# A change to a kernel

A Trainium2 kernel in raw Bass. Each change is traced through the code before it is run; then its result is given, and at the end why.

## The inputs

From the reference program:

~~~python
D_MODEL = 1024
BATCH = 1
SEQ = 512
DEPTH = 1
GRID_W = 64
PLE_DIM = 256
ATT_HEADS = 8
ATT_KV_HEADS = 2
HEAD_DIM = 128
Q_BLOCK = 128
ROPE_THETA = 10000.0
DN_HEADS = 8
DN_DK = 128
DN_DV = 128
CONV_K = 5
CHUNK = 64
EPS = 1e-6
ATT_W = ATT_HEADS * HEAD_DIM
KV_W = ATT_KV_HEADS * HEAD_DIM
DN_KW = DN_HEADS * DN_DK
DN_VW = DN_HEADS * DN_DV
IN_SIZES = (ATT_W, KV_W, KV_W, ATT_W,
            DN_KW, DN_KW, DN_VW, 2 * DN_HEADS, 2 * DN_HEADS, DN_VW,
            D_MODEL, D_MODEL)
IN_W = ATT_W + 2 * KV_W + ATT_W + 2 * DN_KW + DN_VW + 4 * DN_HEADS + DN_VW + 2 * D_MODEL
DEPTH_2 = 2
N_MIXERS = 2
SB_HEADS = 16
SB_HEAD_DIM = D_MODEL // SB_HEADS
DIFF_HEADS = 8
DIFF_HEAD_DIM = D_MODEL // (2 * DIFF_HEADS)
DIFF_V_DIM = 2 * DIFF_HEAD_DIM
ROPE_THETA_2 = 500000.0
ROT_DIM = DIFF_HEAD_DIM // 4
D_FF = -(-8 * D_MODEL // (3 * 256)) * 256
NEG_INF = -1e30
N_SB = (DEPTH_2 + 1) // 2
N_DIFF = DEPTH_2 // 2
_drawn_inputs = setup_inputs
def setup_inputs(seed=0):
    out = dict(first_inputs(seed))
    for name, value in second_inputs(seed + 1).items():
        if name != "x":
            out[name + "_2"] = value
    return out
def setup_inputs(seed=0):
    import zlib
    import numpy as np
    out = dict(_drawn_inputs(seed))
    spreads = {}
    factors = {'q_norm': 8.0,
     'k_norm': 8.0,
     'dn_norm': 3.491,
     'norm_post': 3.733,
     'ple_norm': 4.334,
     'attn_norm_2': 4.256,
     'q_norm_2': 8.0,
     'k_norm_2': 8.0,
     'lambda_q1_2': 4.366,
     'lambda_k1_2': 3.401,
     'lambda_q2_2': 3.251,
     'lambda_k2_2': 8.0,
     'sub_norm_2': 146.119,
     'ffn_norm_2': 4.393}
    for name, (base, spread) in spreads.items():
        noise = np.random.default_rng([zlib.crc32(name.encode()), seed]).standard_normal(out[name].shape)
        drawn = base * np.exp(spread * noise) if base else spread * noise
        out[name] = __import__('jax').numpy.asarray(drawn.astype(out[name].dtype))
    for name, factor in factors.items():
        out[name] = (out[name] * factor).astype(out[name].dtype)
    return out
~~~

## The kernel

This version passes the check below. Parts that the changes do not touch are left out, as marked.

~~~python
import math
from contextlib import ExitStack
import numpy as np
import concourse.bass as bass
from concourse import mybir
F32 = mybir.dt.float32
F32R = mybir.dt.float32r
I32 = mybir.dt.int32
ALU = mybir.AluOpType
ACT = mybir.ActivationFunctionType
AX_X = mybir.AxisListType.X
S = 512
# ... lines 13 to 26 left out
for _n, _w in (("norm_pre", 8), ("norm_post", 8), ("ple_norm", 8), ("attn0", 8), ("attn1", 8), ("ffn0", 8),
               ("ffn1", 8), ("q_norm", 1), ("k_norm", 1), ("dn_norm", 1), ("sub_norm", 1), ("q2", 1), ("k2", 1),
               ("q2r", 1), ("k2r", 1), ("sgn2", 1),
# ... lines 30 to 34 left out
PE_B, DV_B, AC_B, PO_B = 0.86, 0.69, 0.62, 1.25
# ... lines 36 to 46 left out
        self.kind, self.key, self.n = kind, key, n
# ... lines 48 to 52 left out
        self.held, self.before, self.i = [False] * n, [None] * n, -1
# ... lines 54 to 62 left out
class Banks:
# ... lines 64 to 77 left out
    def give(self, u):
        self.held[u.slot] = False
        self.free_at[u.slot] = self.order.bank_free[u.b] = self.order.now
class Operand:
    def __init__(self, sem, hi, lo):
        self.sem, self.hi, self.lo = sem, hi, lo
        self.ready, self.seen, self.t = {}, set(), {}
class Order:
    def __init__(self):
        self.steps, self.at, self.count = [], {}, {}
        self.clock = {"PE": 0.0, "DV": 0.0, "AC": 0.0, "PO": 0.0, "DMA": 0.0}
# ... lines 89 to 91 left out
        self.now, self.margin, self.block = 0.0, MARGIN, 0
        self.pair_done, self.n_pair_marks, self.pair_t = {}, 0, {}
    def behind(self, *steps):
        self.now = max([self.now] + [s.t for s in steps if s])
    def due(self, t):
        return self.forced or t <= self.clock["PE"] - self.margin
    def add(self, kind, *key, cost=(), after=0.0, u=None):
        n = self.count[kind] = self.count.get(kind, 0) + 1
        st = Step(kind, key, n)
        self.steps.append(st)
        self.at[(kind,) + key] = st
        t = max(self.now, after)
        if u:
            st.u, t = u, max(t, u.t)
        if cost and cost[0][0] == "PE" and self.aside != (kind not in ("mul", "tok")):
            self.aside = not self.aside
            self.clock["PE"] += CHANGE
        for q, c in cost:
            t = self.clock[q] = max(self.clock[q], t + (HOP if cost[0][0] != "PE" or t > self.now else 0.0)) + c
        self.now = st.t = t
        return st
    def main(self, kind, *key, cost=(), after=0.0, u=None):
        self.now = self.clock["PE"]
# ... lines 115 to 117 left out
    def advance(self, lane):
        n = len(self.steps)
        self.now = max(lane[1], 0.0)
# ... lines 121 to 126 left out
        lane[1] = self.now
# ... lines 128 to 167 left out
def arrange(o, n_pairs):
    main = Banks(o, [0, 1])
    def split(p, parts=range(4), half=None):
        if p >= n_pairs:
            return
        for a in parts:
# ... lines 174 to 176 left out
            if half != 0:
                o.pair_t[p] = o.main("w_lo", p, a, cost=[("DV", DV_B)], after=o.at["w_hi", p, a].t).t
# ... lines 179 to 246 left out
    def low(op, k, kind, *key, then=None):
        t_hi = o.now
        def run():
            st = o.main(kind, *key, cost=[("DV", DV_B)], after=t_hi)
            op.ready[k], op.t[k] = (kind, st.n), st.t
            if then:
                then(st)
        o.later.append(run)
    h = Operand("h_lo", "hh", "hl")
    side = list(range(2, 8))
    ring = Banks(o, side[0:3])
    obank = Banks(o, [side[5]], told=False)
    def banked(kind, *key, cost, hold=False, bank=None):
        u = (bank or ring).take()
        st = o.add(kind, *key, cost=cost, u=u)
        if not hold:
            (bank or ring).give(u)
        return st
    o.main("start")
    o.main("norm_sq", cost=[("AC", 5.0), ("DV", 0.7)])
    split(0)
    u = ring.take()
    o.main("norm", cost=[("PE", 0.9), ("AC", 6.0), ("DV", 6.0)], u=u)
    ring.give(u)
    for k in range(KT):
        h.ready[k] = ("h_lo", k + 1)
    rope_tmp, q_slots = Slots(1), Slots(2)
    def rope_lane(key, u):
        yield "AC"
        while not rope_tmp.ready():
            yield "AC"
        i, old = rope_tmp.take()
        o.behind(old)
# ... lines 280 to 286 stand in the diff
        while not ring.ready():
            yield "PE"
        banked("ar_ss", key, cost=[("PE", PE_B), ("AC", AC_B), ("AC", AC_B)])
        o.behind(turned)
        yield "DV"
        o.add("ar_rot", key, cost=[("DV", DV_B), ("PO", PO_B)])
        yield "DV"
        iq, q_old = None, None
        if key[0] == "q":
            while not q_slots.ready():
                yield "DV"
            iq, q_old = q_slots.take()
            o.behind(q_old)
        st = o.add("ar_out", key, cost=[("DV", DV_B), ("DV", DV_B)])
        st.iq, st.q_old = iq, q_old
        rope_tmp.give(i, st)
    def a_rope(key):
        def done(u):
            u.t = o.clock["PE"]
            o.spawn("rope", rope_lane(key, u))
        return done
    def v_done(tb, u):
        st = o.main("av_out", tb, cost=[("AC" if tb % 2 else "DV", 0.4)])
        st.u = u
        main.give(u)
    kbanks = Banks(o, [side[3], side[4]])
    gemm2(h, [a_rope("k0"), a_rope("k1")], kbanks)
    gemm_tok(h, v_done)
    o.until(lambda: kbanks.ready(2))
    obank_att, scan_bank = Banks(o, [side[3]]), Banks(o, [side[4]])
    u, u2 = obank_att.take(), scan_bank.take()
    st = o.main("gate_mm", cost=[("PE", 5.6), ("DV", 1.2), ("PE", 0.4)], u=u)
    st.u2 = u2
# ... lines 320 to 331 left out
    o.add("g_row", cost=[("DMA", 2.0)])
    t_row = o.now
    for d in range(2):
        o.now = t_row
        o.add("g_ld", 0, d, cost=[("DMA", 3.0)])
# ... lines 337 to 340 left out
    def att_lane(hd):
# ... lines 342 to 345 left out
        for qb in range(5):
# ... lines 347 to 356 left out
            t = max(o.now, o.at["at_n", hd, qb - 1].t) if qb else o.now
            if qb:
                banked("at_t", hd, qb - 1, cost=[("PE", 0.45), ("AC" if qb % 2 else "DV", DV_B)])
                o.now = t
            if qb < 4:
                banked("at_s", hd, qb, cost=[("PE", PE_B), ("DV", DV_B), ("AC", AC_B)]).iq = iq
# ... lines 363 to 372 left out
        st = o.add("at_m", hd, cost=[("DV", DV_B)])
        st.u, st.i = uo, o.at["az_out", hd].i
        ua_outs[st.i] += 1
        st.out_n = ua_outs[st.i]
        obank_att.give(uo)
        ua_slots.give(st.i, st)
    def silu_lane(kind, hd, u, i, old):
# ... lines 380 to 384 left out
        st = o.add(kind + "_out", hd, cost=[("DV", DV_B)])
        st.u, st.i = u, i
# ... lines 387 to 401 left out
    def conv_lane(i, ip, t_in):
        hd, what = i % 8, "qkv"[i // 8]
# ... lines 404 to 409 left out
        for j in range(5):
            st = o.add("cv_t", i, j, cost=[("DV", 0.8 if j else 0.5)], after=t_in)
# ... lines 412 to 419 left out
        st = o.add("cv_act", i, cost=[("DV", DV_B)])
        st.ia, st.ip, st.lane, st.lane_n = ia, ip, lane, sigs[lane]
# ... lines 422 to 435 left out
        st = o.add("cv_sq", i, cost=[("AC", AC_B)])
        st.ia, st.ip = ia, ip
# ... lines 438 to 442 left out
        if what == "q" and hd:
            o.behind(o.at["pr_kk", hd - 1])
        st = banked("cv_r", i, cost=[("PE", PE_B), ("AC", AC_B), ("AC", AC_B)])
        st.ip = ip
        yield "DV"
        st = o.add("cv_n", i, cost=[("DV", DV_B)])
        st.ia, st.ip, st.hd, st.what = ia, ip, hd, what
        st.keep = kept[hd] if what == "k" else None
        pads.give(ip, st)
        acc.give(ia, st)
        if what == "k":
            yield "PE"
            while not ring.ready():
                yield "PE"
            st = banked("tr_k", hd, cost=[("PE", 0.45), ("AC", AC_B)])
            st.keep = kept[hd]
    def prep_lane(hd):
        while ("cv_n", 8 + hd) not in o.at or ("cv_n", hd) not in o.at:
            yield
        while not work.ready():
            yield
        _, w_old = work.take()
        ikeep, k_old = kept[hd]
        o.behind(w_old, o.at["cv_n", hd], o.at["cv_n", 8 + hd])
        def add(kind, *key, cost, ring_=True, hold=False):
            st = banked(kind, *key, cost=cost, hold=hold) if ring_ else o.add(kind, *key, cost=cost)
            st.hd, st.keep, st.k_old, st.w_old = hd, ikeep, k_old, w_old
            return st
        for d in range(2):
            o.behind(o.at["g_ld", hd, d])
            yield "DV"
# ... lines 474 to 480 stand in the diff
            yield "PE"
        while not ring.ready(2):
            yield "PE"
        st = add("pr_kk", hd, cost=[("PE", 1.7), ("DV", 2 * DV_B), ("DV", 8 * DV_S), ("DV", 1.0)], hold=True)
        st.u2 = ring.take()
        ring.give(st.u)
        ring.give(st.u2)
        yield
        add("lv_0", hd, cost=[("PO", 0.8), ("PO", 0.8), ("DV", 0.4), ("DV", 0.3)], ring_=False)
        for s in range(1, 5):
            yield "PE"
            while not ring.ready():
                yield "PE"
            add("lv_m", hd, s, cost=[("PE", 0.35), ("AC", 0.4)]).s = s
            yield "PE"
            while not ring.ready():
                yield "PE"
            add("lv_x", hd, s, cost=[("PE", 0.35), ("DV", 0.4), ("DV", 0.35)]).s = s
        add("lv_e", hd, cost=[("AC", 1.2), ("DV", 0.8)], ring_=False)
        yield "PE"
        while not ring.ready():
            yield "PE"
        add("lv_p1", hd, cost=[("PE", 0.25), ("AC", 0.3)])
        yield "PE"
        while not ring.ready(2):
            yield "PE"
        st = add("lv_p2", hd, cost=[("PE", 0.3), ("DV", 1.2)], hold=True)
        st.u2 = ring.take()
        ring.give(st.u)
        ring.give(st.u2)
        yield "PE"
# ... lines 512 to 517 left out
        st = add("lv_q2", hd, cost=[("PE", 0.25), ("DV", 0.5)])
        work.give(0, st)
    def scan_lane(hd):
# ... lines 521 to 525 left out
        def add(kind, s, cost, banked_=True):
            st = banked(kind, hd, s, cost=cost, bank=scan_bank) if banked_ else o.add(kind, hd, s, cost=cost)
            st.hd, st.s, st.keep, st.ou = hd, s, ikeep, ou
            return st
        for s in range(4):
            if s < 3:
                add("sc_kd", s, [("PO", 1.3)], False)
                o.now -= 1.3
# ... lines 534 to 536 left out
            t = o.now
            add("sc_v", s, [("PE", 0.43), ("AC", 0.72)])
            if s > 0:
                t, o.now = o.now, t
                st = add("sc_oq", s, [("PE", 0.43)], False)
                st.first, first, o.now = first, False, max(t, o.now)
            yield "PE"
            t = o.now
            if s < 3:
                add("sc_s", s, [("PE", 0.43), ("DV", 2 * DV_S)])
            t, o.now = o.now, t
            st = add("sc_o", s, [("PE", 0.43)], False)
            st.first, first, o.now = first, False, max(t, o.now)
# ... lines 550 to 553 left out
    def out_lane(hd, ikeep, ou):
        keep.give(ikeep, scan_last[hd])
        yield "AC"
        st = o.add("on_a", hd, cost=[("AC", AC_B), ("AC", AC_B)])
        st.u = ou
# ... lines 559 to 563 left out
        st = banked("on_b", hd, cost=[("PE", PE_B), ("AC", AC_B), ("AC", AC_B), ("DV", DV_B), ("DV", DV_B)])
        dz_slots.give(hd % 2, st)
    o.margin = MARGIN_1
    for hd in range(8):
# ... lines 568 to 587 left out
    def load_lane():
# ... lines 589 to 591 left out
        o.now += 2.0
        for which in ("ya", "yd"):
            for k in range(KT):
# ... lines 595 to 598 left out
                st = o.add("re_ld", which, k, cost=[("DMA", 1.5)])
                st.i, st.old = i, old
                o.spawn("halv", half_lane(which, k, st))
                yield
    def half_lane(which, k, ld):
        o.now = max(o.now, ld.t + 1.5)
        yield "AC"
        st = o.add("re_hi", which, k, cost=[("AC", AC_B)])
        st.i, st.ld = ld.i, ld
        yield "DV"
        st = o.add("re_lo", which, k, cost=[("DV", DV_B)])
        st.i = ld.i
        op = ya if which == "ya" else yd
        op.ready[k], op.t[k] = ("re_lo", st.n), st.t
        stage_slots.give(ld.i, st)
    def gate_lane(which, m, u):
        if which == "att" and m == 1:
# ... lines 616 to 618 left out
        if which == "att" and m == 3:
# ... lines 620 to 622 left out
        if which == "att" and m == 4:
# ... lines 624 to 626 left out
            o.now += 2.0
        for j in range(3):
            yield "AC"
            st = o.add("gt_sig", which, m, j, cost=[("AC", AC_B)], after=u.t)
# ... lines 631 to 633 left out
    def gate_done(which, m):
        def done(u):
            u.t = o.clock["PE"]
            o.spawn("gate", gate_lane(which, m, u))
        return done
    o.spawn("load", load_lane())
    for which in ("att", "dn"):
        for m in range(KT):
            gemm(h, KT, gate_done(which, m))
    mix = Operand("mix_lo", "mix_h", "mix_l")
    def ya_done(m):
        def done(u):
            st = o.main("ya_out", m, cost=[("DV", DV_B)])
# ... lines 647 to 649 left out
    def yd_done(m):
        def done(u):
            st = o.main("yd_out", m, cost=[("DV", DV_B), ("DV", DV_B), ("AC", AC_B)])
# ... lines 653 to 673 left out
        st = o.main("sq", name, k, cost=[("AC", AC_B)])
        st.src, st.k, st.name, st.first, st.i, st.adder = src, k, name, n == 0, n % 2, None
        st.old, st.last = s["free"][n % 2], s["add"] or ("sq", st.n)
# ... lines 677 to 685 left out
        st = o.main("rstd", name, cost=[("PE", PE_B), ("AC", AC_B), ("AC", AC_B)])
        st.u, st.name, st.last, st.tail = banks.take(), name, sums[name]["add"], sums[name]["tail"]
        banks.give(st.u)
        return st
    def y_done(m):
        def done(u):
            st = o.main("y_out", m, cost=[("DV", DV_B)])
# ... lines 693 to 707 left out
    def r1_lane():
        for k in range(KT + 1):
            if k < KT:
                o.now = o.at["rstd", "y"].t
                o.add("r1", k, cost=[("DV", DV_B), ("DV", DV_B)])
            if k:
                o.now = max(o.now, o.at["r1_hi", k - 1].t)
                st = o.add("r1_lo", k - 1, cost=[("DV", DV_B)])
                h.ready[k - 1], h.t[k - 1] = ("r1_lo", st.n), st.t
            if k < KT:
                o.now = o.at["r1", k].t
# ... lines 719 to 725 left out
    def z_done(m):
        def done(u):
# ... lines 728 to 731 left out
            def run():
                st = o.main("z_out", m, cost=[("DV", DV_B)])
# ... lines 734 to 747 left out
        st = o.main("fd", name, k, cost=[("AC", AC_B)])
        st.k, st.name = k, name
# ... lines 750 to 754 left out
    def r2_lane():
        for k in range(KT + 1):
            if k < KT:
                o.now = o.at["rstd", "z"].t
                o.add("r2", k, cost=[("DV", DV_B), ("DV", DV_B)])
# ... lines 760 to 765 left out
            if k:
                o.now = o.at["fd", "attn0", k - 1].t
                st = o.add("fd_lo", "attn0", k - 1, cost=[("DV", DV_B)])
                h.ready[k - 1], h.t[k - 1] = ("fd_lo", st.n), st.t
                o.now = max(o.now, o.at["sq", "attn0", k - 1].t)
# ... lines 771 to 778 left out
        st = o.main("rs_col", layer, cost=[("PE", 0.4), ("AC", 0.3)])
        st.u = main.take()
# ... lines 781 to 787 left out
    def split_lane(name, op, k, ready):
        while not all(key in o.at for key in ready):
# ... lines 790 to 794 left out
        st = o.add("os_lo", name, k, cost=[("DV", DV_B)])
        op.ready[k], op.t[k] = ("os_lo", st.n), st.t
    def out_proj(op, name):
        def first_done(m):
            def f(u):
                st = o.main("xo", name, 0, m, cost=[("DV", DV_B)])
# ... lines 801 to 803 left out
        def done(m):
            def f(u):
                st = o.main("xo", name, 1, m, cost=[("DV", DV_B)])
# ... lines 807 to 817 left out
    def ffn(layer):
# ... lines 819 to 822 left out
        def g_done(k, half):
            def done(u):
# ... lines 825 to 827 left out
                st = o.main("f_g", layer, half, k, cost=[("DV", DV_B), ("AC", AC_B)])
# ... lines 829 to 832 left out
        def u_done(k, half):
            def done(u):
                i, old = pr.take()
                st = o.main("f_u", layer, half, k, cost=[("DV", DV_B), ("DV", DV_B), ("AC", AC_B)])
# ... lines 837 to 842 left out
        for half in range(2):
# ... lines 844 to 848 left out
            def d_done(m, half=half):
                def done(u):
                    st = o.main("xd", layer, half, m, cost=[("DV", DV_B)])
# ... lines 852 to 864 left out
    qk, su, sp, wt = Slots(3), [Slots(1), Slots(1)], Slots(3), Slots(2)
    pairs, obs = Banks(o, [side[0], side[2]]), Banks(o, [side[4], side[5]], told=False)
    qk_of = {}
    def stick_front(m):
# ... lines 869 to 871 left out
        for kb in (3, 2, 1, 0):
# ... lines 873 to 884 left out
            o.add("st_p", m, kb, cost=[("DV", 0.15 + 1.08 * f), ("PO", 0.8)])
            if kb == 0:
                qk.give(qk_of[m], o.at["st_z", m, 0])
    def stick_back(m):
# ... lines 889 to 892 left out
        for kb in (3, 2, 1, 0):
# ... lines 894 to 904 left out
            if kb:
                t = o.now
                last = o.add("st_su", m, kb, cost=[("PO", 0.8 + 2 * (f - 0.25))])
                o.now = t
# ... lines 909 to 920 left out
        st = o.add("st_out", m, cost=[("DV", 0.6)])
        st.u = uo
# ... lines 923 to 928 left out
    for m in range(KT):
        o.until(qk.ready)
        iqk, old = qk.take()
        def q_done(u, m=m, iqk=iqk, old=old):
            st = o.main("st_q", m, cost=[("DV", DV_B)])
            st.u, st.iqk, st.old = u, iqk, old
            u.home.give(u)
        def k_done(u, m=m, iqk=iqk, old=old):
            st = o.main("st_k", m, cost=[("DV", DV_B)])
            st.u, st.iqk = u, iqk
            u.home.give(u)
        def scale_first(u):
            o.until(lambda: ("sq_mm", "attn0", 7) in o.at)
            o.drain("r2")
            st = o.main("rstd", "attn0", cost=[("AC", AC_B), ("AC", AC_B)], after=o.at["sq_mm", "attn0", 7].t)
            st.u, st.name, st.tail, st.last = sums["attn0"]["u"], "attn0", None, None
            sum_bank.give(st.u)
            q_done(u)
        if m == 0:
            gemm2(h, [scale_first, k_done], pairs)
        else:
            gemm(h, KT, q_done)
            gemm(h, KT, k_done)
        qk_of[m] = iqk
        if m == 0:
            vproj(0)
    out_proj(oa, "ffn0")
    def trig_lane():
        o.add("trig_load")
        for _ in range(12):
            yield
        o.add("trig_a", cost=[("DV", 1.2)])
        for i in range(2):
            for j in range(4):
                o.add("trig_b", i, j, cost=[("DV", 0.9)])
                yield
        o.add("trig_c", cost=[("AC", 2.5)])
    o.spawn("trig", trig_lane())
    ffn(0)
    o.drain("trig")
    o.main("load_ln_exp")
    o.main("lambda", cost=[("DV", 1.0), ("AC", 0.6)])
    qk, rope_tmp = Slots(3), Slots(2)
    pp, at_slots = Slots(2), Slots(2)
    sbp, ring, obk = Banks(o, [side[0]]), Banks(o, [side[2], side[3], side[4]]), Banks(o, [side[5]])
    on_slot = Slots(1)
    qk_of = {}
    def rope2_lane(which, m, u, iqk, old):
        while not rope_tmp.ready():
            yield "DV"
        i, t_old = rope_tmp.take()
        o.behind(t_old)
# ... lines 981 to 987 stand in the diff
        while not ring.ready():
            yield "AC PE"
        banked("br_ss", which, m, cost=[("PE", PE_B), ("AC", AC_B), ("AC", AC_B)]).i = i
        o.behind(turned)
        yield "DV"
        o.add("br_rot", which, m, cost=[("DV", DV_B), ("PO", PO_B)]).i = i
        yield "DV"
        st = o.add("br_out", which, m, cost=[("DV", DV_B), ("DV", DV_B)])
        st.which, st.iqk, st.old, st.i = which, iqk, old, i
        rope_tmp.give(i, st)
    def score_lane(m):
        while ("br_out", "q", m) not in o.at or ("br_out", "k", m) not in o.at:
            yield
        iqk = qk_of[m]
        while not at_slots.ready():
            yield
        iat, at_old = at_slots.take()
        for qb in range(4):
            f = (qb + 1) / 4
            while not pp.ready() or not sbp.ready():
                yield "DV PE"
            ip, p_old = pp.take()
            o.now = 0.0
            o.behind(o.at["br_out", "q", m], o.at["br_out", "k", m], p_old)
            yield "DV PE"
            st = banked("df_s", m, qb, cost=[("PE", 0.25 + 0.86 * f), ("DV", 0.15 + 1.08 * f), ("AC", 0.25 + 0.42 * f),
                                             ("AC", 0.25 + 0.42 * f)], bank=sbp)
            st.iqk, st.ip, st.old = iqk, ip, p_old
            o.spawn(f"dft{m % 2}", mix_lane(m, qb, ip, iat, at_old, iqk))
            yield "DV"
    def mix_lane(m, qb, ip, iat, at_old, iqk):
        f = (qb + 1) / 4
        o.behind(o.at["df_s", m, qb])
        yield "DV"
        st = o.add("df_p", m, qb, cost=[("DV", 0.15), ("DV", 0.15), ("DV", 0.15 + 0.3 * f), ("DV", 0.15 + 0.54 * f)])
        st.ip = ip
        engine = "AC" if qb % 2 else "DV"
        yield engine + " PE"
        while not ring.ready():
            yield engine + " PE"
        st = banked("df_t", m, qb, cost=[("PE", 0.11 * (qb + 1)), (engine, 0.2 + 0.5 * f)])
        st.ip, st.iat, st.old = ip, iat, at_old
# ... lines 1030 to 1039 left out
        st = banked("df_o", m, cost=[("PE", 2.2), ("AC", AC_B), ("AC", AC_B)], bank=obk)
        st.iat, st.old = iat, on_old
# ... lines 1042 to 1047 left out
        st = o.add("df_out", m, cost=[("DV", DV_B)])
# ... lines 1049 to 1053 left out
    for m in range(KT):
# ... lines 1055 to 1057 left out
        for which in "qk":
            def done(u, which=which, m=m, iqk=iqk, old=old):
                u.t = o.clock["PE"]
                if not m and which == "q":
                    rstd("attn1", ring)
                o.spawn("rop" + which, rope2_lane(which, m, u, iqk, old))
# ... lines 1064 to 1068 left out
def build(nc, wstream, wba, consts, vecs, cossin, pos, xT, pT, outT):
# ... lines 1070 to 1074 left out
    with ctx:
# ... lines 1076 to 1078 left out
        def sem(name):
            if name not in named:
                named[name] = ctx.enter_context(nc.semaphore(name))
            return named[name]
# ... lines 1083 to 1101 left out
        st = sb("st", [128, 2, 2, 128])
# ... lines 1103 to 1147 left out
        for name, ids in (("oa", (34, 35, 36, 37)), ("ob", (20, 21, 22, 39))):
            HI[name + "_h"] = HI["hh"][0:4] + [R(i) for i in ids]
# ... lines 1150 to 1210 left out
            def wait_ge(self, s, n):
                if self.seen.get(id(s), 0) < n:
                    self.seen[id(s)] = n
                    self.engine.wait_ge(s, n)
        def sync(sp):
# ... lines 1216 to 1223 left out
            sp.dma_start(raw[:, 1, :], wstream[1]).then_inc(sem("ld_w1"), 16)
            for q in steps:
                if q.kind == "load":
                    p = q.key[0]
                    sp.wait_ge(sem("w_lo"), 4 * (p - 1))
                    sp.dma_start(raw[:, p % 2, :], wstream[p]).then_inc(sem(f"ld_w{p % 2}"), 16)
                elif q.kind == "at_m":
                    hd = q.key[0]
                    sp.wait_ge(drained[q.u.b], q.u.n)
                    sp.dma_start(spill[:, hd, :], ua[q.i]).then_inc(sem(f"ua_out{q.i}"), 16)
                elif q.kind == "ar_dma":
                    sp.wait_ge(drained[q.u.b], q.u.n)
                    t_, r_ = ar_tmp[0:2]
                    sp.dma_start(r_[0:128:2, :], t_[1:128:2, :]).then_inc(sem("ar_dma"), 16)
                    sp.dma_start(r_[1:128:2, :], t_[0:128:2, :]).then_inc(sem("ar_dma"), 16)
                elif q.kind == "g_row":
                    t = at["gate_t",].u
                    sp.wait_ge(drained[t.b], t.n)
                    sp.dma_start(g_rows, GS[0:16, 0, :]).then_inc(sem("g_row"), 16)
                elif q.kind == "g_ld":
                    hd, d = q.key
                    col = d * 8 + hd
                    if hd:
                        w = at["pr_g", hd - 1, d].n
                        sp.wait_ge(sem("pr_eg"), w)
                        sp.wait_ge(sem("pr_d"), w)
                    else:
                        sp.wait_ge(sem("g_row"), 16)
                    sp.dma_start(GS[:, d, :], g_rows[col:col + 1, :].to_broadcast([128, S])).then_inc(sem(f"g_ld{d}"), 16)
                elif q.kind == "br_dma":
                    if q.n == 1:
# ... lines 1255 to 1263 stand in the diff
                    sp.dma_start(spill2[:, hd, :], on_o).then_inc(sem("on_out"), 16)
                elif q.kind == "re_ld":
                    which, k = q.key
                    if q.n == 1:
                        for i in range(2):
                            sp.wait_ge(sem(f"ua_out{i}"), 64)
                        sp.wait_ge(sem("on_out"), 128)
                    if q.old:
                        sp.wait_ge(sem("re_lo"), q.old.n)
                    src = (spill if which == "ya" else spill2)[:, k, :]
                    sp.dma_start(stage_of[q.i], src).then_inc(sem(f"re_ld{q.i}"), 16)
                elif q.kind == "load_x":
                    sp.wait_ge(sem("mix_lo"), 8)
                    sp.dma_start(x[:, :, :], xT).then_inc(sem("ld_x4"), 16)
                elif q.kind == "load_p":
                    u = at["ya_out", 7].u
                    sp.wait_ge(drained[u.b], u.n)
                    sp.dma_start(pin, pT).then_inc(sem("ld_p"), 16)
                elif q.kind == "trig_load":
                    u = at["xo", "ffn0", 1, 7].u
                    sp.wait_ge(drained[u.b], u.n)
                    sp.dma_start(A(32).bitcast(I32), pos).then_inc(sem("ld_pos"), 16)
                elif q.kind == "store":
                    m = q.key[0]
                    u = at["xd", 1, 1, m].u
                    sp.wait_ge(drained[u.b], u.n)
                    sp.dma_start(outT[:, m, :], x[:, m, :]).then_inc(sem("stored"), 16)
            sp.wait_ge(sem("stored"), 128)
        def tensor(pe):
            w = Waits(pe)
            def mm(out, lhsT, rhs, start, stop):
# ... lines 1295 to 1698 left out
        def vector(dve):
# ... lines 1700 to 1711 left out
            for q in steps:
# ... lines 1713 to 1749 left out
                elif kind == "ar_rot":
                    w.wait_ge(sem("ar_dma"), 32 * q.n)
                    tt(ar_tmp[1], ar_tmp[1], sinA, ALU.mult).then_inc(sem("ar_sin"), 1)
                elif kind == "ar_out":
                    name = q.key[0]
                    t_, r_, rs = ar_tmp
                    w.wait_ge(sem("ar_cos"), at["ar_rot", name].n)
                    w.wait_ge(sem("ar_sin"), at["ar_rot", name].n)
                    tt(t_, t_, r_, ALU.add).then_inc(sem("ar_sum"), 1)
# ... lines 1759 to 1763 left out
                    tt(dst, t_, rs, ALU.mult).then_inc(sem("ar_out"), 1)
# ... lines 1765 to 1854 left out
                elif kind == "pr_g":
                    hd, d = q.key
                    col = d * 8 + hd
                    w.wait_ge(sem(f"g_ld{d}"), 16 * (hd + 1))
# ... lines 1859 to 1953 left out
                elif kind == "os_lo":
                    name, k = q.key
                    w.wait_ge(sem("os_hi"), q.n)
                    tt(HI[name + "_l"][k], o8[k], HI[name + "_h"][k].bitcast(F32), ALU.subtract).then_inc(sem("os_lo"), 1)
                elif kind == "re_lo":
                    which, k = q.key
                    w.wait_ge(sem("re_hi"), q.n)
                    tt(HI[which + "_l"][k], stage_of[q.i], HI[which + "_h"][k].bitcast(F32), ALU.subtract) \
# ... lines 1962 to 2095 left out
                        if quarter:
                            ts(dst, dst, math.pi / 2, None, ALU.add).then_inc(trig.sem, trig.up())
                            w.wait_ge(trig.sem, trig.n)
                        ts(dst, dst, 3.141592, -3.141592, ALU.min, ALU.max).then_inc(sem("trig_b"), 1)
                elif kind == "lambda":
                    kk = A(34)
                    dve.tensor_tensor_reduce(kk[:, 0:64], V("lq1", 0, 64), V("lk1", 0, 64), 1.0, 0.0, ALU.mult, ALU.add,
                                             l1).then_inc(lam.sem, lam.up())
                    dve.tensor_tensor_reduce(kk[:, 64:128], V("lq2", 0, 64), V("lk2", 0, 64), 1.0, 0.0, ALU.mult,
                                             ALU.add, l2).then_inc(lam.sem, lam.up())
                    ts(q2w, V("q2"), 0.125, None, ALU.mult).then_inc(lam.sem, lam.up())
                    stt(out=q2rw, in0=V("q2r"), scalar=0.125, in1=V("sgn2"), op0=ALU.mult, op1=ALU.mult) \
                        .then_inc(lam.sem, lam.up())
                    tt(k2rw, V("k2r"), V("sgn2"), ALU.mult).then_inc(lam.sem, lam.up())
                    ts(subw, V("sub_norm"), 1.0 - LAM_INIT, None, ALU.mult).then_inc(lam.sem, lam.up())
                    w.wait_ge(sem("lam_e"), 2)
                    tt(lam1[:, 1:2], l2, l1, ALU.subtract).then_inc(lam.sem, lam.up())
                    w.wait_ge(lam.sem, lam.n)
                    ts(lam1[:, 1:2], lam1[:, 1:2], LAM_INIT, None, ALU.subtract).then_inc(lam.sem, lam.up())
                    w.wait_ge(sem("trig_c"), 1)
                    ts(cosk, cos2, V("k2"), None, ALU.mult).then_inc(sem("rope_c"), 1)
                    w.wait_ge(sem("rope_c"), 1)
                    ts(cos2, cos2, q2w, None, ALU.mult).then_inc(sem("rope_c"), 1)
                    ts(sin_of["q"], sin2, q2rw, None, ALU.mult).then_inc(sem("rope_c"), 1)
                    w.wait_ge(sem("rope_c"), 3)
                    ts(sin2, sin2, k2rw, None, ALU.mult).then_inc(sem("rope_c"), 1)
                elif kind == "br_in":
                    full(q.u)
                    if q.n == 1:
                        w.wait_ge(sem("rstd"), at["rstd", "attn1"].n)
                    if q.old:
                        w.wait_ge(sem("br_out"), q.old.n)
# ... lines 2128 to 2134 stand in the diff
                    w.wait_ge(sem("br_cos"), at[("br_rot",) + q.key].n)
                    w.wait_ge(sem("br_sin"), at[("br_rot",) + q.key].n)
                    tt(t_, t_, r_, ALU.add).then_inc(sem("br_sum"), 1)
                    w.wait_ge(sem("br_sum"), q.n)
                    w.wait_ge(sem("br_rs"), at[("br_ss",) + q.key].n)
                    if q.old:
                        full(q.old.u)
                    tt(qk2_of[q.iqk][q.which == "k"], t_, rs, ALU.mult).then_inc(sem("br_out"), 1)
                elif kind == "df_s":
                    n, i = 128 * q.key[1] + 128, 2 * ((q.n - 1) % 8)
                    full(q.u)
                    dve.tensor_reduce(mx[:, i:i + 2], two(q.u, n), AX_X, ALU.max, negate=True).then_inc(sem("df_max"), 1)
                elif kind == "df_p":
                    s = at[("df_s",) + q.key]
                    i = 2 * ((s.n - 1) % 8)
                    n = 128 * q.key[1] + 128
                    p1, p2 = (pp_of[q.ip][:, j, 0:n] for j in range(2))
                    empty(s.u)
                    dve.reciprocal(ri[:, i:i + 2], sm[:, i:i + 2]).then_inc(rcp.sem, rcp.up())
                    w.wait_ge(rcp.sem, rcp.n)
                    if q.n == 1:
                        w.wait_ge(lam.sem, lam.n)
                    tt(ri[:, i:i + 2], ri[:, i:i + 2], lam1, ALU.mult).then_inc(rcp.sem, rcp.up())
                    w.wait_ge(rcp.sem, rcp.n)
                    ts(p1, p1, ri[:, i:i + 1], None, ALU.mult).then_inc(sem("df_scale"), 1)
                    w.wait_ge(sem("df_scale"), q.n)
                    stt(out=p1, in0=p2, scalar=ri[:, i + 1:i + 2], in1=p1, op0=ALU.mult, op1=ALU.add) \
                        .then_inc(sem("df_p"), 1)
                elif kind == "df_t" and q.key[1] % 2 == 0:
                    qb = q.key[1]
                    n = 128 * qb + 128
                    full(q.u)
# ... lines 2167 to 2175 left out
        def scalar(act):
# ... lines 2177 to 2219 left out
            for q in steps:
# ... lines 2221 to 2248 left out
                elif kind == "ar_in":
                    t_, r_, rs = ar_tmp
# ... lines 2251 to 2257 left out
                    f(t_, psum[q.u.b][:, :], ACT.Identity, scale=qw if name[0] == "q" else V("k_norm")) \
# ... lines 2259 to 2314 left out
                elif kind == "pr_g":
                    hd, d = q.key
                    w.wait_ge(sem(f"g_ld{d}"), 16 * (hd + 1))
# ... lines 2318 to 2361 left out
                elif kind == "os_hi":
# ... lines 2363 to 2369 left out
                    copy(HI[name + "_h"][k], o8[k]).then_inc(sem("os_hi"), 1)
                elif kind == "re_hi":
                    which, k = q.key
# ... lines 2373 to 2375 left out
                    copy(HI[which + "_h"][k], stage_of[q.i]).then_inc(sem("re_hi"), 1)
                elif kind == "gt_sig":
                    which, m, j = q.key
                    g = gate_of[which][m]
                    if which == "att" and m == 1 and j == 0:
                        w.wait_ge(sem("cv_n"), 16)
                        w.wait_ge(sem("cv_act"), 24)
                    if which == "att" and m == 3 and j == 0:
                        full(at["tr_v", 7].u)
                    if which == "att" and m == 4 and j == 0:
# ... lines 2386 to 2509 left out
        def gpsimd(po):
# ... lines 2511 to 2516 left out
            for q in steps:
                kind = q.kind
                if kind == "ar_rot":
                    t_ = ar_tmp[0]
                    w.wait_ge(sem("ar_dma"), 32 * q.n)
                    tt(t_, t_, cosA, ALU.mult).then_inc(sem("ar_cos"), 1)
# ... lines 2523 to 2550 left out
                        t = at["tr_k", hd].u
                        w.wait_ge(drained[t.b], t.n)
                        w.wait_ge(sem("gate_edec"), 1)
                    for d in range(2):
                        c, col = chunk(d, s), d * 8 + hd
                        i = po.tensor_scalar(kdt[:, d, :], g4(keep_of[q.keep]["kt"])[:, c, :],
                                             g3(edec)[:, c, col:col + 1], None, ALU.mult)
                    i.then_inc(sem("sc_kd"), 1)
                elif kind == "sq" and q.adder == "sq_pool":
                    acc, tmp, _ = SQ[q.name]
                    w.wait_ge(sem("sq"), q.n)
                    w.wait_ge(sem(q.last[0]), q.last[1])
                    tt(acc, acc, tmp[q.i], ALU.add).then_inc(sem("sq_pool"), 1)
                elif kind == "st_p":
                    sp = sp_of[at[("st_z",) + q.key].isp][:, :, 0:128]
                    w.wait_ge(sem("st_sp"), q.n)
                    tt(sp, sp, C["strict_u"].unsqueeze(1).to_broadcast([128, 2, 128]), ALU.mult) \
                        .then_inc(sem("st_mask"), 1)
                elif kind == "st_su":
                    m, kb = q.key
                    n, su, sp = S - 128 * kb, su_of[m % 2], sp_of[q.isp]
                    if kb < 3:
                        w.wait_ge(filled[q.u.b], q.u.f)
                        w.wait_ge(sem("st_sum"), at["st_su", m, kb + 1].n)
                        tt(su[:, :, kb * 128 + 128:S], su[:, :, kb * 128 + 128:S], sp[:, :, 128:n], ALU.add)
                    elif q.sum_old:
                        w.wait_ge(filled[q.sum_old.u.b], q.sum_old.u.f)
                    w.wait_ge(sem("st_mask"), at["st_p", m, kb].n)
                    po.tensor_copy(su[:, :, kb * 128:kb * 128 + 128], sp[:, :, 0:128]).then_inc(sem("st_sum"), 1)
                elif kind == "lambda":
                    w.wait_ge(sem("f_u"), 2 * FFN_HALF)
                    for _, _, r_ in br_tmp:
# ... lines 2583 to 2589 stand in the diff
                    t_ = br_tmp[q.i][0]
                    tt(t_, t_, cos_of[q.key[0]], ALU.mult).then_inc(sem("br_cos"), 1)
        block_ = ctx.enter_context(nc.Block())
        block_.sync(sync)
        block_.tensor(tensor)
        block_.vector(vector)
        block_.scalar(scalar)
        block_.gpsimd(gpsimd)
def shape_constants():
    i = np.arange(128)
    one = lambda m: m.astype(np.float32)
    r, c = i[:, None], i[None, :]
    m = {"ident": one(r == c), "ones": np.ones((128, 128), np.float32), "blk64": one(r // 64 == c // 64),
         "tri_u": one(r <= c), "tri_l": one(r >= c), "neg_tri_l": -one(r >= c),
         "neg_ones": -np.ones((128, 128), np.float32), "strict_u": one(r < c), "neg_ge": -1e30 * one(r >= c),
         "neg64": -1e30 * one((r < 64) & (c < 64))}
    lev = []
    for s in range(5):
        w = 1 << s
        f = one((r // (2 * w) == c // (2 * w)) & (r % (2 * w) < w) & (c % (2 * w) >= w))[:32, :32]
        lev.append(np.tile(np.concatenate([f, f.T], axis=1), (4, 1)))
    lev.append(np.tile(np.concatenate([np.eye(32), np.zeros((32, 32))], axis=1).astype(np.float32), (4, 1)))
    for n, j in (("lev01", 0), ("lev23", 2), ("lev4i", 4)):
        m[n] = np.concatenate([lev[j], lev[j + 1]], axis=1)
    cst = np.stack([m[n].astype(np.float32) for n in CONST_NAMES], axis=1)
    t = np.arange(S)
    inv = (np.float32(10000.0) ** (-np.arange(32, dtype=np.float32) / np.float32(32))).astype(np.float32)
    ang = np.concatenate([(t // 64).astype(np.float32)[:, None] * inv, (t % 64).astype(np.float32)[:, None] * inv], 1)
    sgn = np.where(i % 2 == 0, -1.0, 1.0)[:, None]
# ... lines 2619 to 2627 stand in the diff
    def fm(w, c0, n=1, k0=0, k1=None):
        k1 = w.shape[0] // 128 if k1 is None else k1
        for m in range(n):
            for k in range(k0, k1):
                blocks.append(w[k * 128:k * 128 + 128, c0 + m * 128:c0 + m * 128 + 128])
                if len(blocks) == 16:
                    out.append(np.concatenate(blocks, axis=1))
                    blocks.clear()
    def fm2(w, c0, w1, c1):
        for k in range(8):
            fm(w, c0, 1, k, k + 1)
            fm(w1, c1, 1, k, k + 1)
    def tm(w, c0, n):
        assert not blocks
        for j in range(n):
            out.append(w[:, c0 + j * 256:c0 + j * 256 + 256].reshape(8, 128, 256).transpose(1, 0, 2).reshape(128, 2048))
    w = a["w_in"][0]
    fm2(w, 1024, w, 1152)
    tm(w, 1280, 1)
    for hd in range(8):
        fm(w, 2560 + 1024 + 128 * hd)
        fm(w, 128 * hd)
        fm(w, 2560 + 128 * hd)
        fm(w, 1536 + 128 * hd)
        fm(w, 2560 + 2048 + 128 * hd)
        if hd:
            fm(w, 5664 + 128 * (hd - 1))
    fm(w, 5664 + 128 * 7)
    fm(w, 6688, 8)
    fm(w, 7712, 8)
    fm(a["w_br_att"][0], 0, 8)
    fm(a["w_br_dn"][0], 0, 8)
    fm(a["w_out"][0], 0, 8)
    fm(a["w_ple_proj"][0], 0, 8)
    fm2(a["w_ple_gate"][0], 0, a["w_ple_gate"][0], 128)
    fm(a["w_ple_gate"][0], 256, 6)
    for i in range(2):
        w = a["w_in_2"][i]
# ... lines 2666 to 2674 stand in the diff
            fm(a["w_out_2"][i], 0, 8, k0, k1)
        for half in range(2):
            for k in range(FFN_HALF * half, FFN_HALF * half + FFN_HALF):
                fm(a["w_gate_2"][i], 128 * k)
                fm(a["w_up_2"][i], 128 * k)
            for m in range(8):
                fm(a["w_down_2"][i], 128 * m, 1, FFN_HALF * half, FFN_HALF * half + FFN_HALF)
    assert not blocks
    return np.stack(out)
def vectors(a, inv2):
    v = np.zeros((128, NVEC), np.float32)
    def put(name, arr):
        s, n = VECS[name]
        v[:, s:s + n] = arr
    col = lambda w: w.reshape(8, 128).T
    for name, arr in (("norm_pre", a["norm_pre"][0]), ("norm_post", a["norm_post"][0]), ("ple_norm", a["ple_norm"][0]),
                      ("attn0", a["attn_norm_2"][0]), ("attn1", a["attn_norm_2"][1]), ("ffn0", a["ffn_norm_2"][0]),
                      ("ffn1", a["ffn_norm_2"][1])):
        put(name, col(arr))
# ... lines 2694 to 2706 stand in the diff
    for name, key in (("lq1", "lambda_q1_2"), ("lk1", "lambda_k1_2"), ("lq2", "lambda_q2_2"), ("lk2", "lambda_k2_2")):
        put(name, a[key][0][None, :])
    put("invf", inv2)
    return v
def feature_major(m):
    n = m.shape[1] // 128
    return np.ascontiguousarray(m.T.reshape(n, 128, m.shape[0]).transpose(1, 0, 2))
def kernel(**inputs):
    import concourse.bacc as _bacc
    from concourse.bass_utils import run_bass_kernel_spmd as _run
    a = {k: np.asarray(v) for k, v in inputs.items()}
    cst, cossin, inv2 = shape_constants()
    arrays = {
        "wstream": lay_out(a),
        "wba": np.ascontiguousarray(a["w_in"][0][:, 5632:5664].reshape(8, 128, 32).transpose(1, 0, 2).reshape(128, 256)),
        "consts": cst,
        "vecs": vectors(a, inv2),
        "cossin": cossin,
        "pos": np.ascontiguousarray(np.broadcast_to(a["positions_2"], (128, S))),
        "xT": feature_major(a["x"][0]),
        "pT": feature_major(a["p"][0, 0]),
    }
    nc = _bacc.Bacc("TRN2", target_bir_lowering=False, num_devices=1)
    args = [nc.dram_tensor(n, v.shape, mybir.dt.from_np(v.dtype), kind="ExternalInput").ap() for n, v in arrays.items()]
    out = nc.dram_tensor("out_0", (128, KT, S), F32, kind="ExternalOutput").ap()
    build(nc, *args, out)
    r = _run(nc, [arrays], core_ids=[0])
    got = r.results[0]["out_0"]
    return np.ascontiguousarray(got.transpose(1, 0, 2).reshape(1024, S).T)[None]
~~~

## The check

Each version is built for the chip and then run in the instruction-level simulator with its race detector on. The run must end, and the outputs must be finite and agree with the reference within bounds. A version can fail by a data race, a semaphore race, a deadlock, NaN or inf, wrong values, a read of memory that it has not written, or a refusal by the build. The simulator fills memory that was never written with NaN and refuses most reads of bytes that still belong to an earlier tile.

## Change 1, to the kernel above

~~~diff
--- before.py
+++ after.py
@@ -280,7 +280,7 @@
         st = o.add("ar_in", key, cost=[("AC", AC_B), ("AC", AC_B)], after=u.t)
         st.u, st.old = u, old
         u.home.give(u)
-        t_in, turned = o.now, o.add("ar_dma", key, cost=[("DMA", 3.0)])
+        t_in, turned = o.now, o.add("ar_dma", key, cost=[("DMA", 4.0)])
         turned.u = u
         o.now = t_in
         yield "PE"
@@ -474,7 +474,7 @@
             add("pr_g", hd, d, cost=[("AC", AC_B), ("DV", 4 * DV_S)], ring_=False)
             if hd < 7:
                 t = o.now
-                o.add("g_ld", hd + 1, d, cost=[("DMA", 3.0)])
+                o.add("g_ld", hd + 1, d, cost=[("DMA", 4.0)])
                 o.now = t
             yield
             add("pr_e", hd, d, cost=[("AC", AC_B), ("PO", PO_B), ("PO", PO_B)], ring_=False)
@@ -981,7 +981,7 @@
         st = o.add("br_in", which, m, cost=[("DV", DV_B), ("AC", AC_B)], after=u.t)
         st.u, st.which, st.old, st.i = u, which, t_old, i
         main.give(u)
-        t_in, turned = o.now, o.add("br_dma", which, m, cost=[("DMA", 2.5)])
+        t_in, turned = o.now, o.add("br_dma", which, m, cost=[("DMA", 3.5)])
         turned.u, turned.i = u, i
         o.now = t_in
         yield "AC PE"
@@ -1255,9 +1255,8 @@
                         sp.wait_ge(sem("rope_z"), 1)
                     sp.wait_ge(drained[q.u.b], q.u.n)
                     t_, r_ = br_tmp[q.i][0], br_tmp[q.i][2]
-                    for a in (0, 64):
-                        sp.dma_start(r_[a:a + 8, :], t_[a + 8:a + 16, :]).then_inc(sem("br_dma"), 16)
-                        sp.dma_start(r_[a + 8:a + 16, :], t_[a:a + 8, :]).then_inc(sem("br_dma"), 16)
+                    sp.dma_start(r_[0:128:8, :], t_[4:128:8, :]).then_inc(sem("br_dma"), 16)
+                    sp.dma_start(r_[4:128:8, :], t_[0:128:8, :]).then_inc(sem("br_dma"), 16)
                 elif q.kind == "on_b":
                     hd = q.key[0]
                     sp.wait_ge(sem("on_b"), q.n)
@@ -2128,7 +2127,7 @@
                     tt(br_tmp[q.i][0], psum[q.u.b][:, :], SQ["attn1"][2], ALU.mult).then_inc(drained[q.u.b], 1)
                 elif kind == "br_rot":
                     r_ = br_tmp[q.i][2]
-                    w.wait_ge(sem("br_dma"), 64 * q.n)
+                    w.wait_ge(sem("br_dma"), 32 * q.n)
                     tt(r_, r_, sin_of[q.key[0]], ALU.mult).then_inc(sem("br_sin"), 1)
                 elif kind == "br_out":
                     t_, rs, r_ = br_tmp[q.i]
@@ -2583,7 +2582,7 @@
                         i = po.memset(r_, 0.0)
                     i.then_inc(sem("rope_z"), 1)
                 elif kind == "br_rot":
-                    w.wait_ge(sem("br_dma"), 64 * q.n)
+                    w.wait_ge(sem("br_dma"), 32 * q.n)
                     w.wait_ge(sem("br_sq"), at[("br_in",) + q.key].n)
                     if q.n == 1:
                         w.wait_ge(sem("rope_c"), 4)
@@ -2619,9 +2618,13 @@
     cs = np.stack([np.repeat(np.cos(ang), 2, axis=1).T, sgn * np.repeat(np.sin(ang), 2, axis=1).T], axis=1)
     inv2 = np.zeros((128, 1), np.float32)
     f2 = (np.float32(500000.0) ** (-np.arange(0, 16, 2, dtype=np.float32) / np.float32(16))).astype(np.float32)
-    for b in (0, 8, 64, 72):
-        inv2[b:b + 8, 0] = f2
+    for b in (0, 4):
+        inv2[b::8, 0] = np.concatenate([f2, f2])
     return np.ascontiguousarray(cst), np.ascontiguousarray(cs.astype(np.float32)), inv2
+SPREAD = np.zeros(128, np.int64)
+for _h in (0, 64):
+    SPREAD[_h:_h + 64:8], SPREAD[_h + 4:_h + 64:8] = _h + np.arange(8), _h + 8 + np.arange(8)
+    SPREAD[_h:_h + 64][np.arange(64) % 4 > 0] = _h + 16 + np.arange(48)
 def lay_out(a):
     out = []
     blocks = []
@@ -2666,9 +2669,12 @@
         for m in range(8):
             if m == 0 and i == 0:
                 fm2(w, 0, w, 1024)
-            else:
+            elif i == 0:
                 fm(w, 128 * m)
                 fm(w, 1024 + 128 * m)
+            else:
+                fm(w[:, 128 * m + SPREAD], 0)
+                fm(w[:, 1024 + 128 * m + SPREAD], 0)
             if m == 0:
                 tm(w, 2048, 4)
         for k0, k1 in ((0, 4), (4, 8)):
@@ -2694,13 +2700,12 @@
     for name, key in (("q_norm", "q_norm"), ("k_norm", "k_norm"), ("dn_norm", "dn_norm"), ("sub_norm", "sub_norm_2")):
         put(name, a[key][0][:, None])
     for name, key in (("q2", "q_norm_2"), ("k2", "k_norm_2")):
-        both = np.concatenate([a[key][0], a[key][0]])
+        both = np.concatenate([a[key][0], a[key][0]])[SPREAD]
         put(name, both[:, None])
         turned = both.copy()
-        for s in (0, 64):
-            turned[s:s + 8], turned[s + 8:s + 16] = both[s + 8:s + 16], both[s:s + 8]
+        turned[0::8], turned[4::8] = both[4::8], both[0::8]
         put(name + "r", turned[:, None])
-    put("sgn2", np.where(np.arange(128) % 64 < 8, -1.0, 1.0)[:, None])
+    put("sgn2", np.where(np.arange(128) % 8 < 4, -1.0, 1.0)[:, None])
     put("conv", a["conv_w"][0].reshape(5, 24, 128).transpose(2, 1, 0).reshape(128, 120))
     put("a_log", a["a_log"][0].reshape(1, 16))
     put("dt_bias", a["dt_bias"][0].reshape(1, 16))
~~~

### Trace

1. The diff, hunk by hunk.
- `ar_dma` cost 3.0 to 4.0: schedule model only; moves `ar_rot`, `ar_out` in `o.steps`.
- `g_ld` (hd+1) cost 3.0 to 4.0: moves `pr_g`; semaphores `g_ld0`, `g_ld1`.
- `br_dma` cost 2.5 to 3.5: moves `br_rot`, `br_out`, and the reuse of the two `rope_tmp` slots.
- Sync queue, `br_dma`: four DMAs of 8 contiguous partitions become two DMAs of 16 partitions with step 8; buffers `br_tmp[i][0]` (`t_`), `br_tmp[i][2]` (`r_`); 32 increments per step instead of 64.
- Vector `br_rot`: wait `64 * q.n` becomes `32 * q.n`.
- GpSimd `br_rot`: same change.
- `inv2` rows respread; new host table `SPREAD`.
- `lay_out`: layer 1 q and k weight columns permuted by `SPREAD`.
- `vectors`: `q2`, `k2`, `q2r`, `k2r`, `sgn2` respread.

2. `SPREAD` by hand. For `_h = 0`: rows 0,8,…,56 get 0..7; rows 4,12,…,60 get 8..15; the 48 rows with index % 4 > 0 get 16..63. `SPREAD[_h:_h + 64]` is a view, so the masked assignment lands. For `_h = 64` the same, shifted by 64. It is a permutation that stays inside each 64-row half, so a per-half sum of squares and the q·k product over a half are unchanged, since q and k share the permutation. `tm(w, 2048, 4)` for v is not permuted and needs no permuting.

3. Rotation pairs. Row 8j holds original column j, row 8j+4 holds column j+8 (plus 64 in the upper half). `r_[0:128:8] <- t_[4:128:8]` and `r_[4:128:8] <- t_[0:128:8]` swap exactly these pairs, 16 rows each. `inv2[b::8, 0]` has 16 entries and gets `[f2, f2]`, so rows 8j and 8j+4 both get `f2[j % 8]`. `turned[0::8], turned[4::8] = both[4::8], both[0::8]` reads from `both` and writes the copy, so no aliasing. `sgn2` is −1 on rows with index % 8 < 4: −1 at row 8j, +1 at 8j+4, as in the old layout (−1 on the first eight). The other rows of `r_` stay at the zero from `po.memset(r_, 0.0)`, and `tt(r_, r_, sin…)` keeps them zero. `fm(w[:, 128 * m + SPREAD], 0)` gives 8 blocks as before, so the weight stream length is unchanged. The arithmetic matches the old version.

4. Legality of the stepped-partition DMA. The step sits in dim 0 of the access pattern. The Trainium skill, DMA: Bandwidth & Descriptors, warns only about non-leading dims stepping partitions, since the descriptor generator takes the partition from dim 0; `[0:128:8, :]` keeps the later dim inside the row. Source and destination have equal shape [16, 512] and dtype. No refusal follows.

5. Count on `br_dma`. `rope2_lane` runs for m = 0..7 and which in "qk": 16 steps, 2 DMAs each, final value 512. Wait `32 * q.n` uses the n of `br_rot`: 32, 64, …, 512. The last wait is reachable, so the count itself closes no deadlock.

6. Is value 32·n met only by the DMAs of the matching `br_dma`? One semaphore serves both slots: `qk, rope_tmp = Slots(3), Slots(2)`, and the lanes are spawned apart as `"rop" + which`, so q and k lanes run side by side. Before step n+1 the sync queue waits only on `rope_z` (first step) and `sp.wait_ge(drained[q.u.b], q.u.n)`, the evacuation of its own bank. It does not wait on `br_dma` itself. The same skill page states that completion is not FIFO per issuing engine and that with two DMAs in flight on one semaphore a wait can be filled by the later DMA's increments. So the wait for 32·n is unambiguous only if the DMAs of step n+1 are issued after some wait on 32·n.

7. How that order can arise. `drained` is incremented by vector `br_in`: `tt(br_tmp[q.i][0], psum[q.u.b]…).then_inc(drained[q.u.b], 1)`. The vector queue runs `steps` in order. If `br_rot` n, with `w.wait_ge(sem("br_dma"), 32 * q.n)`, stands before `br_in` n+1 in `steps`, then DMA n+1 is behind the wait. If `br_in` n+1 stands first, nothing orders them: slot reuse `w.wait_ge(sem("br_out"), q.old.n)` reaches back only two steps (n+1 waits on n−1).

8. What the cost change does to that order. For one m, gemm q finishes, lane q spawns, gemm k follows. In model time, `br_rot` q is added only after `o.behind(turned)` and a `yield`, and becomes due at `t <= clock["PE"] - margin`. `turned.t` = end of `br_in` (0.69 + 0.62 plus hops) + HOP + the DMA cost, now 3.5 instead of 2.5. `br_in` k becomes due one gemm later: 8 k-tiles, several units. Old path about 1.3 + 2.5 + hops; new path 1 unit longer. The margin between the two shrinks by 1.0 on each of 16 steps. At m = 0 `rstd("attn1", ring)` delays the q lane further. The gemm cost and the lane-picking loop (lines 128–167, 179–246) are left out, so the exact order is not formed here.

9. Following the suspicion. If `br_in` k precedes `br_rot` q for any m: DMAs A,B (q, slot 0) and C,D (k, slot 1) are in flight together; value 32·n can be reached by A+C, so the vector and GpSimd waits can be met by different increments, and `r_` is read with B unfinished. That is a semaphore race. The code shows no line that excludes it; only the old timing could have excluded it, and the change moves the timing toward it.

10. `ar_dma`. `rope_tmp = Slots(1)`: `ar_in` n+1 follows `ar_out` n through `st.old`, which follows `ar_rot`'s wait `32 * q.n`. Longer cost cannot put two steps in flight; the `old` wait line in scalar is left out.

11. `g_ld`. Sync waits `pr_eg` and `pr_d` of `pr_g` hd−1 before reloading `GS[:, d, :]`, and readers wait `16 * (hd + 1)` on a per-d semaphore. One DMA per semaphore in flight, whatever the cost. The shift reorders the phase-1 lanes, many of whose waits are keyed by `at[...]` lookups and so follow the order.

12. Weighing. Layout, operands and counts are sound. The one exposed point is the shared `br_dma` semaphore across two slots, guarded by no explicit wait and now by 1.0 less model time. The code in `ar_rot` and `g_ld` stays closed. The race is possible rather than shown, since the ordering loop is unseen, and a gemm of eight k-tiles is probably longer than the 3.5-unit path plus its lead-in, which keeps `br_rot` n ahead of `br_in` n+1. The forecast is a pass, with the `r_` read in `br_rot` as the riskiest access, closed by `w.wait_ge(sem("br_dma"), 32 * q.n)` standing ahead of the next `br_in`; a semaphore race is the failure if it does not.

Verdict before the run: it passes the check (chance of passing: 60 in 100).

### Result

The version failed with a semaphore race.

~~~text
SemaphoreRace: SP (I-452) increments semaphore 144:br_dma from 224 to 240 and is not ordered after Pool (I-21440)'s wait for it >= 224, which can be met by SP (I-447) (incremented it to 208), SP (I-448) (incremented it to 224) and also by SP (I-448) (incremented it to 224) and this update: on hardware the wait may pass after either.
~~~

## Trying a fix

Step 9 of the trace found this. SP I-447 and I-448 are the pair of `br_dma` step 7, which makes 32 * 7 = 224. I-452 starts step 8 before anything has proved 224 reached, so it can stand in for a missing increment at Pool I-21440.

~~~diff
--- before.py
+++ after.py
@@ -1255,4 +1255,6 @@
                         sp.wait_ge(sem("rope_z"), 1)
                     sp.wait_ge(drained[q.u.b], q.u.n)
+                    if q.n > 1:
+                        sp.wait_ge(sem("br_dma"), 32 * (q.n - 1))
                     t_, r_ = br_tmp[q.i][0], br_tmp[q.i][2]
                     sp.dma_start(r_[0:128:8, :], t_[4:128:8, :]).then_inc(sem("br_dma"), 16)
~~~

SP now waits for 32 * (q.n - 1) before each later pair, so every new increment is ordered after all those that the Pool and Vector waits counted. The wait concerns DMAs already issued and can close no cycle. Counts and buffers stay the same. The remaining risk is that the q and k lanes reach `br_rot` in another order than `br_dma`, or a second fault from the moved schedule; both look small. Chance of passing: 88 in 100.

The patched version passed the check.

The run confirms that making each later `br_dma` pair wait for `32 * (q.n - 1)` removes the race; the patched version was not run on a chip. This cures the fault and keeps every line of the change. It gives up overlap between the pairs of the two slots, and holds later SP work behind that wait. The same wait in Vector's `br_in`, ahead of its `drained` increment, would give the same order; that variant was not run.

## Why change 1 failed

For a wait for at least a count, an uncounted increment is safe when it is ordered after the wait or after the increments that the wait counted. The increment of SP I-452 was ordered after neither. The rule on completion comes from the Trainium skill, DMA: Bandwidth & Descriptors, as step 6 says.

The earlier kernel shared the semaphore too, with `64 * q.n`. Only the order of `steps` protected it: likely Vector's `br_rot` n stood before `br_in` n+1. The raised costs likely moved that order; the loop that forms it is left out, and no run shows which cost did.

If the wait passes early, a chip can be harmed (not run): `tt(t_, t_, cos_of[q.key[0]], ALU.mult)` may overwrite `t_` while a DMA of that step still reads it.

The trace in hindsight. Step 9 reached the race and said "The code shows no line that excludes it". Step 12 then dropped it: a gemm "is probably longer than the 3.5-unit path plus its lead-in". That rested on a gemm cost guessed in step 8. Step 8 also omitted printed delays ahead of `br_rot`: `while not ring.ready()` and `br_ss`, on a ring shared with `df_t`. `Slots(2)`, one semaphore, no ordering wait and a raised cost pointed to a semaphore race.

Step 7's test holds for Pool's wait as well: a Vector wait on the count ahead of `br_in` n+1 puts the next DMA behind the counted increments. The report therefore shows that this order was missing between `br_rot` 7 and `br_in` 8, so the claim of step 12 that the gemm "keeps `br_rot` n ahead of `br_in` n+1" was false.

Step 9 named only the read of `r_`; the Pool step overwrites `t_`, the DMA source. The counts of step 5 (16 steps, 512) hold. The patched version passed, so no second fault showed.

To carry over. When a change alters costs that reorder a generated schedule, and DMAs into two slots share one semaphore, check that explicit waits put the next slot's DMA behind the wait of every engine that consumes the count, or behind the increments which those waits count. If those waits give that order only through the place of the steps in the generated queues, the version is safe as long as that place holds, and the order must be checked again after every change of a cost.
